# Transformer blocks with differential attention, retention, mLSTM, banded attention and feed-forward layers

A Trainium2 kernel in raw Bass, and a series of changes to it. Each change is traced through the code, then its result is given.

Weight chunks stream through the two slots of `RAW`; the scalar engine copies each into a rounded high part `WH`, and the vector engine subtracts to get the low part `WL`. Activations are split the same way into `XH` and `XL` or pairs of `FR` slots, and a product of split operands is taken as three matmuls into one of eight PSUM banks. `make_plan` fixes the order of steps, tiles and chunk releases, and five engine programs follow this plan, each in its own queue. Nothing but semaphores orders the engines: each count stands for a number of finished instructions or DMAs, and `Prog.wait_ge` emits a wait only when the value exceeds what that engine has already waited for.

## The inputs

The reference program's inputs, by name, type and shape:

~~~text
x: float32 [1, 512, 1024]
norm_w: float32 [1, 1024]
w_in: float32 [1, 1024, 3584]
q_norm_w: float32 [1, 64]
k_norm_w: float32 [1, 64]
lambda_q1: float32 [1, 64]
lambda_k1: float32 [1, 64]
lambda_q2: float32 [1, 64]
lambda_k2: float32 [1, 64]
subln_w: float32 [1, 128]
ret_decay_fwd: float32 [1, 4]
ret_decay_bwd: float32 [1, 4]
w_out: float32 [1, 1024, 1024]
positions_2: int32 [1, 512]
norm_mix_w_2: float32 [2, 1024]
norm_ffn_w_2: float32 [2, 1024]
norm_final_w_2: float32 [1024]
mlstm_w_in_2: float32 [1, 1024, 3088]
mlstm_b_gate_2: float32 [1, 16]
mlstm_norm_w_2: float32 [1, 1024]
mlstm_w_out_2: float32 [1, 1024, 1024]
attn_w_in_2: float32 [1, 1024, 1536]
attn_sink_2: float32 [1, 16]
attn_w_out_2: float32 [1, 1024, 1024]
ffn_w_in_2: float32 [2, 1024, 5632]
ffn_w_out_2: float32 [2, 2816, 1024]
~~~

## The kernel

This version passes the check below. Parts that the changes do not touch are left out, as marked.

~~~python
import concourse.bass as bass
from concourse import mybir
ALU = mybir.AluOpType
ACT = mybir.ActivationFunctionType
F32 = mybir.dt.float32
F32R = mybir.dt.float32r
I32 = mybir.dt.int32
AX_X = mybir.AxisListType.X
S = 512
D = 1024
KT = 8
EPS = 1e-6
NEG = -1e30
LAMBDA_INIT = 0.8 - 0.6 * 1.0
SLOPES = [2.0 ** (-8.0 * (i + 1) / 4) for i in range(4)]
FH = 11
MAGIC = 12582912.0
NFR, NFT, NSC = 25, 12, 1200
C_N1, C_MIX0, C_MIX1, C_FFN0, C_FFN1, C_FIN, C_MLN = 0, 8, 16, 24, 32, 40, 48
C_QN, C_KN, C_SUB, C_BG = 56, 57, 58, 59
C_LAM, C_DEC, C_SINK, NSMALL = 60, 316, 324, 340
K_ID, K_TF, K_TB, K_BAND, K_PERM, K_GS, K_FREQ, K_SGN, NCONST = (
    0, 128, 256, 384, 768, 896, 898, 899, 900)
GROUPS = ((0, 1), (1, 2), (2, 4), (4, 6), (6, 8))
B_ORDER = ("a0", "a1", "q0", "g0", "q1", "g1", "q2", "q3", "v0", "v1", "r0", "r1", "g2", "g3")
M_ORDER = ("q0", "v0", "g0", "q1", "g1", "V1", "w2", "q2", "g2", "q3", "v3", "g3")
A_ORDER = (("k", 0, 0), ("q", 0, 2), ("v", 0, 1), ("q", 1, 3), ("q", 2, 4), ("q", 3, 5))
FREED = {"va": "vout", "vr": "vout", "mv": "vout", "av": "vout", "q": "qk1", "g": "gev", "r": "rt", "mq": "mqt",
         "mk": "mkl", "mg": "mgev", "rope": "rope1", "o": "xadd", "fg": "fg", "fu": "fu", "dn": "xadd"}
SHIFT = {
# ... lines 31 to 77 left out
    def __init__(self, e, sems):
        self.e, self.sems, self.met = e, sems, {}
    def wait_ge(self, name, value):
        if value > self.met.get(name, 0):
            self.met[name] = value
            self.e.wait_ge(self.sems[name], value)
class Tile:
    def __init__(self, kind, i, j, u, bank, base, after):
        self.kind, self.i, self.j, self.u, self.bank, self.base, self.after = kind, i, j, u, bank, base, after
class Plan:
    def __init__(self):
        self.chunks, self.split, self.tiles, self.freed, self.bank = [], {}, [], {}, {}
        self.steps, self.begin, self.release, self.group = [], {}, {}, {}
        self.misc, self.places = {}, {}
    def chunk(self, ap, nk, width):
        self.chunks.append((ap, nk, width))
    def wl(self, j, k):
        if j < 2:
            return 2 * next(g for g, (a, b) in enumerate(GROUPS) if a <= k < b) + j + 1
        return self.split[j, k // 2]
    def read(self, j):
        return 9 + j if j < 2 else max(self.split[j, p] for p in range((self.chunks[j][1] + 1) // 2))
    def tile(self, kind, i, j, u, bank, base):
        t = Tile(kind, i, j, u, bank, base, self.bank.get(bank))
        self.freed[FREED[kind]] = n = self.freed.get(FREED[kind], 0) + 1
        t.freed = self.bank[bank] = (FREED[kind], n)
        self.tiles.append(t)
        return len(self.tiles) - 1
# ... lines 106 to 113 left out
    def ev(self, *units):
        self.steps[-1][1].extend(units)
    def side(self, at, *units):
        for u in units:
            self.places[u] = at + SHIFT.get(u, 0)
    def free(self, j, p):
        if j < 2:
            return 0
        same = self.chunks[j][1:] == self.chunks[j - 2][1:] == (8, 256)
        last = (self.chunks[j - 2][1] + 1) // 2 - 1
        return self.release[j - 2, p if same else last]
    def fm(self, kind, i, j, u, bank, base):
        t = self.tile(kind, i, j, u, bank, base)
        for s in range(4):
            n = self.step(("fm", t, s), [j], s if u == 1 or kind == "mg" else None)
        self.tiles[t].done = n
        return t
# ... lines 131 to 153 left out
def make_plan(A):
    P = Plan()
# ... lines 156 to 178 left out
    t0 = [P.tile("va", i, 0, i, i, 0) for i in range(4)]
# ... lines 180 to 188 left out
    for c in B_ORDER[2:]:
# ... lines 190 to 194 left out
        if c == "v0":
            for i in range(4):
                t = P.tile("vr", i, j, i, bank, 0)
# ... lines 198 to 240 left out
    def out_stage(base, j, banks):
        m0, n = len(P.steps), len(banks)
        ts = [P.tile("o", d, j + d // 2, d % 2, banks[d], base) for d in range(n)]
# ... lines 244 to 249 left out
        for d in range(n, 8):
            t = P.tile("o", d, j + d // 2, d % 2, (0, 1, 2, 3)[(d - n + (2 if n == 3 else 0)) % 4], base)
# ... lines 252 to 281 left out
    for c in M_ORDER:
# ... lines 283 to 287 left out
        if c == "V1":
            for i in range(4):
                t = P.tile("mv", (1, i), j, i, bank, 8)
# ... lines 291 to 294 left out
        elif c[0] == "v":
            for i in range(4):
                t = P.tile("mv", (n, i), j, i, bank, 8)
# ... lines 298 to 340 left out
    def ffn(l, j, base):
        bank = 0
        for half in range(2):
# ... lines 344 to 363 left out
            for dp in range(4):
# ... lines 365 to 367 left out
                ts = [P.tile("dn", (l, half, 2 * dp + u), j, u, bank + u, base) for u in range(2)]
# ... lines 369 to 383 left out
    for kind, pr, _ in A_ORDER:
        marka[kind, pr] = len(P.steps)
        if kind == "v":
            for i in range(4):
                t = P.tile("av", i, j, i, bank, 24)
# ... lines 389 to 426 left out
def blocks_kernel(nc, A, out):
    P = make_plan(A)
    units = P.units()
    chunks, tiles, wl = P.chunks, P.tiles, P.wl
    def sb(name, shape, dt=F32):
        return nc.alloc_sbuf_tensor(name, shape, dt)
    XT = sb("XT", [128, KT, S])
    XH = sb("XH", [128, KT, S], F32R)
    XL = sb("XL", [128, KT, S], F32R)
    RB = sb("RB", [128, S])
    ACC = sb("ACC", [128, S])
    RAW = sb("RAW", [128, 2, 2048])
    WH = sb("WH", [128, 2, 2048], F32R)
    WL = sb("WL", [128, 2, 2048], F32R)
    CO = sb("CO", [128, NCONST])
    SM = sb("SM", [128, NSMALL])
    G = sb("G", [128, KT, S])
    at, _ = nc.bump_sbuf(4 * 4 * 258 * 4)
    VF = nc.alloc_sbuf_tensor_at("VF", [128, 4 * 4 * 258], F32, offset=at)
    at, _ = nc.bump_sbuf(NFR * S * 4)
    FR = nc.alloc_sbuf_tensor_at("FR", [128, NFR, S], F32R, offset=at)
    FP = nc.alloc_sbuf_tensor_at("FP", [128, NFR, S], F32, offset=at)
    FT = sb("FT", [128, NFT, S])
    STR = sb("STR", [128, 896])
    ONE = sb("ONE", [128, 128])
    MH = sb("MH", [128, 32])
    SC = sb("SC", [128, NSC])
    PS = nc.alloc_psum_tensor("PS", [128, 8, 512], F32)
    ROWS = nc.dram_tensor("rows", (64, S), F32, kind="Internal").ap()
    class Sems(dict):
        def __missing__(self, name):
            self[name] = nc.alloc_semaphore("s_" + name)
            return self[name]
    sems = Sems()
    used = [0]
    def col(n=1):
        used[0] += n
        assert used[0] <= NSC
        return SC[:, used[0] - n:used[0]]
    IDN = CO[:, K_ID:K_ID + 128]
    GS2 = CO[:, K_GS:K_GS + 2]
    VT = VF[:, 0:4096].rearrange("p (a i n) -> p a i n", a=2, i=4)
    VM = VF[:, :].rearrange("p (s i n) -> p s i n", s=4, i=4)
    VA = VF[:, 0:1024].rearrange("p (i n) -> p i n", i=4)
    DIST = FP[:, 16:19, :].rearrange("p a n -> p (a n)")
    DECAY = [STR, FP[:, 19:21, :].rearrange("p a n -> p (a n)")]
    PT = VF[:, 1024:4096].rearrange("p (x n) -> p x n", n=384)
# ... lines 474 to 488 left out
    def qk_slot(x):
        return 4 * (x // 2 % 3) + 2 * (x % 2)
    RQ_SLOT = {(0, 0): 4, (0, 1): 6, (1, 0): 8, (1, 1): 10}
    PROD = (21, 22, 23, 24, 0, 1)
    MIX = ((12, 13, 14, 15, 2, 3, 16, 17, 4, 5, 6, 7, 8, 9, 10, 11),
           (22, 23, 4, 5, 6, 7, 8, 9, 10, 11, 24, 12, 13, 14, 0, 1),
           (20, 21, 22, 23, 4, 5, 6, 7, 8, 9, 10, 11, 12, 13, 14, 15))
    def mix_slot(k):
        m = MIX[k // 8]
        return m[2 * (k % 8)], m[2 * (k % 8) + 1]
    def m_slot(hd, u):
        return 4 * (hd % 3) + 2 * u
    def a_slot(x):
        return 2 * x
    def gt_slot(hd, n):
        return 12 + 5 * (hd % 2) + n
    def hid_slot(f):
        return 2 * (f % FH), 2 * (f % FH) + 1
    def w_of(W, j, k, c):
        wdt = chunks[j][2]
        return W[:, j % 2, k * wdt + c.start:k * wdt + c.stop]
    def both(W, k):
        return W[:, 0:2, 256 * k:256 * k + 256]
    def c128(i):
        return slice(128 * i, 128 * i + 128)
    def free_mix(p, k):
# ... lines 515 to 525 left out
    def tensor_program(e):
        p = Prog(e, sems)
        def mm(o, l, r, start, stop):
            return e.matmul(o, l, r, start=start, stop=stop, skip_group_check=True)
        def mm3(o, L, R, start, stop):
            mm(o, L[0], R[0], start, False)
            mm(o, L[0], R[1], False, False)
            return mm(o, L[1], R[0], False, stop)
        def pair3(o, L, R):
            for i, j in ((0, 0), (0, 1), (1, 0)):
                t = [mm(o[u], L[u][i], R[u][j], i + j == 0, i == 1) for u in range(2)]
            return t
        def cols(b, src, one, width, first=True):
            for i in range(4):
                t = mm(PS[:, b, width * i:width * i + width], src(i), one, True, True)
            return t
        def turn(b, src):
            for i in range(4):
                t = e.transpose(PS[:, b, c128(i)], src(i), IDN)
            return t
        def spread(b, rc):
            return turn(b, lambda i: rc[:, i:i + 1].to_broadcast([128, 128]))
        def bank_free(t):
            if tiles[t].after is not None:
                p.wait_ge(*tiles[t].after)
        def vf(k):
            if k == 0:
                p.wait_ge("one", 1)
                for i in range(14):
                    mm(PS[:, 7, 0:128], ONE[:, :], ONE[:, :], True, True)
            p.wait_ge("wl", max(wl(0, k), wl(1, k)))
            p.wait_ge("xl", k + 1)
            for i in range(4):
                t = mm3(PS[:, i, :], (XH[:, k, c128(i)], XL[:, k, c128(i)]), (both(WH, k), both(WL, k)), k == 0, k == KT - 1)
            t.then_inc(sems["su"], 1)
        def fm(t, s):
            T = tiles[t]
            c = slice(128 * T.u, 128 * T.u + 128)
            if s == 0:
                bank_free(t)
            for k in (2 * s, 2 * s + 1):
                p.wait_ge("wl", wl(T.j, k))
                p.wait_ge("xl", T.base + k + 1)
                m = mm3(PS[:, T.bank, :], (w_of(WH, T.j, k, c), w_of(WL, T.j, k, c)), (XH[:, k, :], XL[:, k, :]),
                        k == 0, k == KT - 1)
            m.then_inc(sems["su"], 1)
        def tm2(t, s):
            T = tiles[t]
            if s == 0:
                bank_free(t)
            for k in (2 * s, 2 * s + 1):
                p.wait_ge("wl", wl(T.j, k))
                p.wait_ge("wl", wl(T.j + 1, k))
                m = mm3(PS[:, T.bank, :], (XH[:, k, c128(T.u)], XL[:, k, c128(T.u)]), (both(WH, k), both(WL, k)),
                        k == 0, k == KT - 1)
            m.then_inc(sems["su"], 1)
        def tm(t, s):
            T = tiles[t]
            if s == 0:
                bank_free(t)
            w = slice(0, 256)
            for k in range(4 * s, 4 * s + 4):
                p.wait_ge("wl", wl(T.j, k))
                m = mm3(PS[:, T.bank, w], (XH[:, k, c128(T.u)], XL[:, k, c128(T.u)]),
                        (w_of(WH, T.j, k, w), w_of(WL, T.j, k, w)), k == 0, k == KT - 1)
            m.then_inc(sems["su"], 1)
        def mixed(t, k):
            T = tiles[t]
            c = slice(128 * T.u, 128 * T.u + 128)
            h, l = mix_slot(T.base + k)
            return mm3(PS[:, T.bank, :], (w_of(WH, T.j, k, c), w_of(WL, T.j, k, c)), (FR[:, h, :], FR[:, l, :]),
                       k == 0, k == KT - 1)
        def o1(every, ts, k):
            base = tiles[ts[0]].base
            if k == 0:
                p.wait_ge(*{0: ("scev", 48), 8: ("pg", 32), 16: ("mdv", P.misc["nb", 3] + 1)}[base])
                for t in every:
                    bank_free(t)
            p.wait_ge("mxl", base + k + 1)
            p.wait_ge("wl", wl(tiles[every[0]].j, k))
            p.wait_ge("wl", wl(tiles[every[0]].j + 1, k))
            for t in ts:
                m = mixed(t, k)
            m.then_inc(sems["su"], 1)
        def outs(t, s):
            if s == 0:
                bank_free(t)
                if tiles[t].base == 16:
                    p.wait_ge("scev", 112)
            for k in (2 * s, 2 * s + 1):
                p.wait_ge("wl", wl(tiles[t].j, k))
                m = mixed(t, k)
            m.then_inc(sems["su"], 1)
        def dn(t, a, s):
            T = tiles[t]
            l, half, d = T.i
            c = slice(128 * T.u, 128 * T.u + 128)
            if a == 0 and s == 0:
                bank_free(t)
            for k in (2 * s, 2 * s + 1):
                if k < 6 - a:
                    f = 6 * a + k
                    h, lo = hid_slot(f)
                    p.wait_ge("wl", wl(T.j + a, k))
                    p.wait_ge("fhl", 22 * l + FH * half + f + 1)
                    m = mm3(PS[:, T.bank, :], (w_of(WH, T.j + a, k, c), w_of(WL, T.j + a, k, c)),
                            (FR[:, h, :], FR[:, lo, :]), f == 0, f == FH - 1)
            m.then_inc(sems["su"], 1)
        def free_misc(u):
            p.wait_ge("mdv", P.misc[u])
        def norm_col(n):
            u = "nc", n
            p.wait_ge("acc", 7 * n + 7)
            p.wait_ge("one", 1)
            free_misc(u)
            cols(7, lambda i: ACC[:, c128(i)], ONE[:, 0:1], 1).then_inc(sems["mpe"], 1)
        def norm_bcast(n):
            p.wait_ge("rc", n + 1)
            p.wait_ge("co", 16)
            free_misc(("nb", n))
            spread(7, rcol[n]).then_inc(sems["mpe"], 1)
        def qk2(x):
            p.wait_ge("qk1", x + 1)
            free_misc(("qk2", x))
            cols(7, lambda i: FT[:, 2 + x % 2, c128(i)], GS2, 2).then_inc(sems["mpe"], 1)
        def qk3(x):
            p.wait_ge("q2n", x + 1)
            free_misc(("qk3", x))
            turn(7, lambda i: FT[:, 2 + x % 2, c128(i)]).then_inc(sems["mpe"], 1)
        def hc(g):
            p.wait_ge("hsq", g + 1)
            free_misc(("hc", g))
            cols(7, lambda i: FT[:, 10 + g % 2, c128(i)], ONE[:, 0:1], 1).then_inc(sems["mpe"], 1)
        def hs(g):
            p.wait_ge("hp", g + 1)
            free_misc(("hs", g))
            spread(7, h_p[g]).then_inc(sems["mpe"], 1)
# ... lines 663 to 671 left out
        def tn(n):
            p.wait_ge("wt", n + 1)
            p.wait_ge("tnev", n)
            turn(4, lambda i: FT[:, 4 + n % 3, c128(i)]).then_inc(sems["tn"], 1)
        def pv(hd):
            p.wait_ge("tnev", 4 * hd + 4)
# ... lines 678 to 707 left out
        def pa(hd, kt):
            n = 4 * hd + kt
            p.wait_ge("mql", hd + 1)
            p.wait_ge("mkl", hd + 1)
            p.wait_ge("pg", 2 * n - 2)
            q, k = m_slot(hd, 0), m_slot(hd, 1)
            mm3(PS[:, 2 + n % 2, :], (FR[:, k, c128(kt)], FR[:, k + 1, c128(kt)]), (FR[:, q, :], FR[:, q + 1, :]),
                True, True).then_inc(sems["ap"], 1)
        def op(hd, i):
            n = 4 * hd + i
            p.wait_ge("pg", 8 * hd + 8)
            p.wait_ge("vout", (12, 16, 16, 20)[hd])
            p.wait_ge("opev", n)
# ... lines 721 to 766 left out
        def last():
            j = len(chunks) - 2
            def tile(th, u, ks):
                c, b = slice(256 * th, 256 * th + 256), 4 + 2 * th + u
                for f in ks:
                    a, k = divmod(f, 6)
                    h, lo = hid_slot(f)
                    cc = slice(u * 128, u * 128 + 128)
                    p.wait_ge("wl", wl(j + a, k))
                    t = mm3(PS[:, b, 0:256], (w_of(WH, j + a, k, cc), w_of(WL, j + a, k, cc)), (FR[:, h, c], FR[:, lo, c]),
                            f == 0, f == FH - 1)
# ... lines 778 to 788 left out
            def spread_out(th):
                p.wait_ge("fino", th + 1)
                for i in range(2):
                    t = e.transpose(PS[:, 2 * th, 128 + 128 * i:256 + 128 * i], f_rc[th][:, i:i + 1].to_broadcast([128, 128]), IDN)
                t.then_inc(sems["c2"], 1)
# ... lines 794 to 819 left out
    def scalar_program(e):
        p = Prog(e, sems)
        def act(o, i, f, scale=1.0, bias=None, accum=None):
# ... lines 823 to 826 left out
            return e.activation(o, i, f, scale=scale, bias=bias, accum_out=accum)
        def copy(o, i, scale=1.0):
            return act(o, i, ACT.Copy, scale=scale)
        def w_parts(j, q):
            nk, wdt = chunks[j][1:]
            r = slice(2 * q * wdt, min(2 * q + 2, nk) * wdt)
            p.wait_ge(f"wd{j % 2}", 16 * (j // 2))
            p.wait_ge("su", P.free(j, q))
            copy(WH[:, j % 2, r], RAW[:, j % 2, r]).then_inc(sems["wh"], 1)
        def high(s, d, wcol):
            copy(XH[:, d, :], XT[:, d, :], scale=SM[:, wcol + d:wcol + d + 1]).then_inc(sems["xh"], 1)
        def square(s, d):
            if d == 0:
                if s:
                    p.wait_ge("mpe", P.misc["nc", s - 1] + 1)
                act(ACC[:, :], XT[:, d, :], ACT.Square).then_inc(sems["sq"], 1)
            else:
                p.wait_ge("acc", 7 * s + d - 2)
                act(FT[:, 8 + d % 2, :], XT[:, d, :], ACT.Square).then_inc(sems["sq"], 1)
        def prologue():
            e.dma_start(SM[:, 0:8], A["small"][:, 0:8]).then_inc(sems["n1"], 16)
            for n in range(2):
                cut = slice(256 * GROUPS[n][0], 256 * GROUPS[n][1])
                e.dma_start(RAW[:, 0, cut], chunks[0][0][:, cut]).then_inc(sems[f"u{n}"], 16)
            p.wait_ge("n1", 16)
            for n, (a, b) in enumerate(GROUPS):
                cut = slice(256 * a, 256 * b)
                p.wait_ge(f"u{n}", 16)
                copy(WH[:, 0, cut], RAW[:, 0, cut]).then_inc(sems["wh"], 1)
                if n:
                    p.wait_ge(f"x{n}", 16)
                    high(0, a, C_N1)
                p.wait_ge(f"v{n}", 16)
                copy(WH[:, 1, cut], RAW[:, 1, cut]).then_inc(sems["wh"], 1)
                if not n:
                    p.wait_ge(f"x{n}", 16)
                    high(0, a, C_N1)
                if b - a == 2:
                    high(0, a + 1, C_N1)
            for d in range(KT):
                square(0, d)
        def ev(t):
            T = tiles[t]
            b, s = PS[:, T.bank, :], T.base // 8
            if T.kind in ("va", "vr"):
                p.wait_ge("su", T.done)
                p.wait_ge("rc", 1)
                copy(VT[:, T.kind == "vr", T.i, :], b, scale=rcol[0][:, T.i:T.i + 1]).then_inc(sems["vout"], 1)
            elif T.kind == "mv":
                hd, i = T.i
                p.wait_ge("su", T.done)
                p.wait_ge("rc", 2)
                p.wait_ge("msv", 1)
                for m in range(2 if hd == 1 else 1):
                    o = copy(VM[:, hd + m, i, 0:256], PS[:, T.bank, 256 * m:256 * m + 256], scale=rcol[1][:, i:i + 1])
                    o.then_inc(sems["mvh" if hd == 1 and m == 0 else "vout"], 1)
            elif T.kind == "av":
                p.wait_ge("su", T.done)
                p.wait_ge("rc", 4)
                p.wait_ge("op", 32)
                copy(VA[:, T.i, :], PS[:, T.bank, 0:256], scale=rcol[3][:, T.i:T.i + 1]).then_inc(sems["vout"], 1)
            elif T.kind == "q":
                p.wait_ge("su", T.done)
                p.wait_ge("qkl", T.i - 1)
                copy(FT[:, T.i % 2, :], b)
# ... lines 892 to 895 left out
            elif T.kind == "r":
                n = 2 * T.i[0] + T.i[1]
                p.wait_ge("rt", n + 1)
                p.wait_ge("scev", 24 if T.i[0] else 16)
                copy(FR[:, RQ_SLOT[T.i], :], FT[:, n % 2, :]).then_inc(sems["rth"], 1)
            elif T.kind == "mq":
                hd = T.i // 2
                p.wait_ge("mqt", hd + 1)
                p.wait_ge("ap", 4 * hd - 8)
                copy(FR[:, m_slot(hd, 0), :], FT[:, 10 + hd % 2, :]).then_inc(sems["mqh"], 1)
            elif T.kind == "mk":
                hd = T.i // 2
                p.wait_ge("su", T.done)
                p.wait_ge("ap", 4 * hd - 8)
                copy(FR[:, m_slot(hd, 1), :], b).then_inc(sems["mkh"], 1)
            elif T.kind == "rope":
                p.wait_ge("su", T.done)
                p.wait_ge("ropr", T.i - 1)
                copy(FT[:, 2 + T.i % 2, :], b, scale=1.0 if T.i < 2 else -0.125).then_inc(sems["rope1"], 1)
            elif T.kind == "o":
                p.wait_ge(*T.freed)
# ... lines 917 to 930 left out
            elif T.kind == "fu":
                n = T.i + 22 * (T.base == 32)
                p.wait_ge("fm", n + 1)
                copy(FR[:, hid_slot(T.i)[0], :], FT[:, 2 + n % 2, :]).then_inc(sems["fhh"], 1)
        def small():
            p.wait_ge("lsa", 1)
            act(lam_e[0], lam_l[0], ACT.Exp)
            act(lam_e[1], lam_l[1], ACT.Exp).then_inc(sems["lse"], 1)
            soft(0, ls[2], ls[1], ls[5], ls[3])
        def soft(n, y, ax, w, u):
            p.wait_ge("lsm", n + 1)
            act(y, ax, ACT.Exp, scale=-1.0).then_inc(sems["lsy"], 1)
            p.wait_ge("lsu", n + 1)
            act(w, u, ACT.Ln).then_inc(sems["lsw"], 1)
        def qk3(x):
            p.wait_ge("mdv", P.misc["qk3", x] + 1)
            p.wait_ge("sc", 8 * (x // 2 - 3) + 8)
            copy(FR[:, qk_slot(x), :], FT[:, x % 2, :]).then_inc(sems["qkh"], 1)
        def sc(n):
            for m in range(2):
                p.wait_ge("scev", 2 * n + m + 1)
                s = FT[:, (4, 7)[m] + n % 3, :]
                act(s, s, ACT.Exp, scale=-1.0, bias=d_nm[n % 4][:, m:m + 1], accum=d_sm[n % 4][:, m:m + 1]).then_inc(sems["exs"], 1)
        def tn(n):
            p.wait_ge("tn", n + 1)
            p.wait_ge("pv", n // 4)
            copy(FP[:, 12 + n % 4, :], PS[:, 4, :]).then_inc(sems["tnev"], 1)
        def head_square(g, b):
            if g >= 2:
                p.wait_ge("mpe", P.misc["hc", g - 2] + 1)
            act(FT[:, 10 + g % 2, :], PS[:, b, :], ACT.Square).then_inc(sems["hsq"], 1)
        def pv(hd):
            p.wait_ge("pv", hd + 1)
            head_square(hd, 5)
# ... lines 965 to 976 left out
        def mix(k):
            free_mix(p, k)
            copy(FR[:, mix_slot(k)[0], :], G[:, k % 8, :]).then_inc(sems["mxh"], 1)
        def gt(n):
            F = lambda i: FT[:, i, :]
# ... lines 982 to 986 left out
        def pa(hd, kt):
            n = 4 * hd + kt
            p.wait_ge("acol", 1)
            for d in range(2):
# ... lines 991 to 994 left out
                if rest.stop > rest.start:
                    p.wait_ge("pg", 2 * (n - 2) + d + 1)
                    act(x[:, rest], FT[:, 8 + d, rest], ACT.Exp, bias=a)
                p.wait_ge("pt", 2 * n + d + 1)
                act(x[:, c128(kt)], x[:, c128(kt)], ACT.Exp).then_inc(sems["pex"], 1)
        def op(hd, i):
            n = 4 * hd + i
            p.wait_ge("opev", n + 1)
            x = FT[:, 4 + n % 4, :]
            act(x[:, 256:512], x[:, 0:256], ACT.Square, accum=o_ss[n % 4]).then_inc(sems["osq"], 1)
        def rr(x):
            p.wait_ge("ropd", x + 1)
            copy(FR[:, a_slot(x), :], FT[:, 2 + x % 2, :]).then_inc(sems["rh"], 1)
        def width(n):
            qb = n // 2 % 4
            return 128 * (min(qb + 2, 4) - max(qb - 1, 0))
# ... lines 1011 to 1017 left out
        def a3(n):
            w = width(n)
            for u in range(2):
                p.wait_ge("at", 2 * n + u + 1)
                p.wait_ge("ap4", n // 2 - 1)
                copy(PT[:, 4 * (n // 2 % 2) + 2 * u + n % 2, 0:w], PS[:, 4 + u, 0:w]).then_inc(sems["a3"], 1)
        def a4(n):
            pr, qb = n // 8, n // 2 % 4
            p.wait_ge("ap4", n // 2 + 1)
            p.wait_ge("mxl", 16)
            copy(G[:, 2 * pr:2 * pr + 2, c128(qb)], PS[:, 6, 0:256].rearrange("p (g n) -> p g n", g=2)).then_inc(sems["a4"], 1)
        def tab(n):
            if n == 9:
# ... lines 1031 to 1034 left out
        def last():
            cw = lambda d: SM[:, C_FIN + d:C_FIN + d + 1]
            p.wait_ge("mxl", 24)
            for d in range(6):
                copy(G[:, d, :], XT[:, d, :], scale=cw(d)).then_inc(sems["fin6"], 1)
            for n, (th, u) in enumerate(((0, 0), (0, 1), (1, 0), (1, 1))):
                c = slice(256 * th, 256 * th + 256)
                p.wait_ge("finx", n + 1)
                act(FT[:, 8 + u, c], XT[:, 6 + u, c], ACT.Square).then_inc(sems["finq"], 1)
                copy(G[:, 6 + u, c], XT[:, 6 + u, c], scale=cw(6 + u)).then_inc(sems["finm"], 1)
        steps = {"w": w_parts, "ev": ev, "small": small, "qk3": qk3, "sc": sc, "tn": tn, "pv": pv, "rv": rv, "dc": dc, "mix": mix,
                 "gt": gt, "pa": pa, "op": op, "rr": rr, "a2": a2, "a3": a3, "a4": a4, "tab": tab, "last": last}
# ... lines 1047 to 1050 left out
    def vector_program(e):
        p = Prog(e, sems)
        steps_done = [0]
        def tt(o, a, b, op):
            return e.tensor_tensor(o, a, b, op)
        def ts(o, a, s1, op0, s2=None, op1=None):
            return e.tensor_scalar(o, a, s1, None, op0) if op1 is None else e.tensor_scalar(o, a, s1, s2, op0, op1)
        def stt(o, a, s, b, op0, op1):
            return e.scalar_tensor_tensor(out=o, in0=a, scalar=s, in1=b, op0=op0, op1=op1)
        def link(ins):
            steps_done[0] += 1
            ins.then_inc(sems["dvc"], 1)
        def linked():
            p.wait_ge("dvc", steps_done[0])
        def w_parts(j, q):
            nk, wdt = chunks[j][1:]
            r = slice(2 * q * wdt, min(2 * q + 2, nk) * wdt)
            p.wait_ge("wh", P.split[j, q])
            tt(WL[:, j % 2, r], RAW[:, j % 2, r], WH[:, j % 2, r].bitcast(F32), ALU.subtract).then_inc(sems["wl"], 1)
        def low(s, d, wcol):
            p.wait_ge("xh", 8 * s + d + 1)
            stt(XL[:, d, :], XT[:, d, :], SM[:, wcol + d:wcol + d + 1], XH[:, d, :].bitcast(F32), ALU.mult,
                ALU.subtract).then_inc(sems["xl"], 1)
        def square_sum(s, d):
            if d:
                p.wait_ge("sq", 8 * s + d + 1)
                p.wait_ge("acc", 7 * s + d - 1)
                tt(ACC[:, :], ACC[:, :], FT[:, 8 + d % 2, :], ALU.add).then_inc(sems["acc"], 1)
        def prologue():
            e.memset(ONE[:, :], 1.0).then_inc(sems["one"], 1)
            for n, (a, b) in enumerate(GROUPS):
                cut = slice(256 * a, 256 * b)
                p.wait_ge("wh", 2 * n + 1)
                tt(WL[:, 0, cut], RAW[:, 0, cut], WH[:, 0, cut].bitcast(F32), ALU.subtract).then_inc(sems["wl"], 1)
                if n:
                    low(0, a, C_N1)
                p.wait_ge("wh", 2 * n + 2)
                tt(WL[:, 1, cut], RAW[:, 1, cut], WH[:, 1, cut].bitcast(F32), ALU.subtract).then_inc(sems["wl"], 1)
                if not n:
                    low(0, a, C_N1)
                if b - a == 2:
                    low(0, a + 1, C_N1)
            for d in range(KT):
                square_sum(0, d)
        def split_low(src, slot):
            return tt(FR[:, slot + 1, :], src, FR[:, slot, :].bitcast(F32), ALU.subtract)
        def rb(s):
            p.wait_ge("mdv", P.misc["nb", s] + 1)
        def ev(t):
            T = tiles[t]
            b, s = PS[:, T.bank, :], T.base // 8
            if T.kind == "g":
                rb(s)
                p.wait_ge("su", T.done)
                tt(G[:, T.i, :], b, RB[:, :], ALU.mult).then_inc(sems["gev"], 1)
            elif T.kind == "r":
                n = 2 * T.i[0] + T.i[1]
                p.wait_ge("su", T.done)
                p.wait_ge("rtl", n - 1)
                stt(FT[:, n % 2, :], b, 0.125 if T.i[0] else 1.0, RB[:, :], ALU.mult, ALU.mult).then_inc(sems["rt"], 1)
                p.wait_ge("rth", n + 1)
                split_low(FT[:, n % 2, :], RQ_SLOT[T.i]).then_inc(sems["rtl"], 1)
            elif T.kind == "mq":
                hd = T.i // 2
                rb(1)
                p.wait_ge("su", T.done)
                stt(FT[:, 10 + hd % 2, :], b, 128 ** -0.5, RB[:, :], ALU.mult, ALU.mult).then_inc(sems["mqt"], 1)
                p.wait_ge("mqh", hd + 1)
# ... lines 1119 to 1126 left out
            elif T.kind == "o":
                p.wait_ge("su", T.done)
                tt(XT[:, T.i, :], XT[:, T.i, :], b, ALU.add).then_inc(sems["xadd"], 1)
                n = (1, 2, 4)[s]
                low(n, T.i, (C_MIX0, C_FFN0, C_FFN1)[s])
                square_sum(n, T.i)
            elif T.kind == "dn":
                l, half, d = T.i
                p.wait_ge("su", T.done)
                tt(XT[:, d, :], XT[:, d, :], b, ALU.add).then_inc(sems["xadd"], 1)
                if half:
                    if l == 0:
                        low(3, d, C_MIX1)
                    square_sum(3 + 2 * l, d)
            elif T.kind == "fg":
                n = T.i + 22 * (T.base == 32)
                rb(s)
                p.wait_ge("su", T.done)
                p.wait_ge("fhl", n - 1)
                tt(FT[:, 2 + n % 2, :], b, RB[:, :], ALU.mult).then_inc(sems["fg"], 1)
            elif T.kind == "fu":
                n = T.i + 22 * (T.base == 32)
                p.wait_ge("su", T.done)
                p.wait_ge("fm", n - 1)
                tt(FT[:, 6 + n % 2, :], b, RB[:, :], ALU.mult).then_inc(sems["fu"], 1)
# ... lines 1152 to 1154 left out
        def fl(n):
            p.wait_ge("fhh", n + 1)
            h, l = hid_slot(n % 22)
            tt(FR[:, l, :], FT[:, 2 + n % 2, :], FR[:, h, :].bitcast(F32), ALU.subtract).then_inc(sems["fhl"], 1)
        def norm_col(n):
            p.wait_ge("mpe", P.misc["nc", n] + 1)
            ts(mcol[n], PS[:, 7, 0:4], 1.0 / D, ALU.mult, EPS, ALU.add).then_inc(sems["mdv"], 1)
        def norm_bcast(n):
            p.wait_ge("mpe", P.misc["nb", n] + 1)
            e.tensor_copy(RB[:, :], PS[:, 7, :]).then_inc(sems["mdv"], 1)
        def soft(n, o, x, tmp):
            nx, ax, y, u, v, w = tmp
            link(ts(nx, x, -1.0, ALU.mult))
            linked()
            tt(ax, x, nx, ALU.max).then_inc(sems["lsm"], 1)
            p.wait_ge("lsy", n + 1)
            ts(u, y, 1.0, ALU.add).then_inc(sems["lsu"], 1)
# ... lines 1172 to 1218 left out
        def qk3(x):
            hd, u = divmod(x, 2)
            w = w8[:, hd:hd + 1] if u == 0 else SM[:, C_KN:C_KN + 1]
            p.wait_ge("mpe", P.misc["qk3", x] + 1)
            stt(FT[:, x % 2, :], FT[:, x % 2, :], w, PS[:, 7, :], ALU.mult, ALU.mult).then_inc(sems["mdv"], 1)
        def qk4(x):
            p.wait_ge("qkh", x + 1)
            split_low(FT[:, x % 2, :], qk_slot(x)).then_inc(sems["qkl"], 1)
# ... lines 1227 to 1254 left out
        def pv(hd):
            head_scale(hd, 5)
        def hc(g):
            p.wait_ge("mpe", P.misc["hc", g] + 1)
            ts(h_m[g], PS[:, 7, 0:4], 1.0 / 128, ALU.mult, EPS, ALU.add).then_inc(sems["mdv"], 1)
        def hs(g):
            p.wait_ge("mpe", P.misc["hs", g] + 1)
            p.wait_ge("hn", g + 1)
            tt(G[:, g, :], G[:, g, :], PS[:, 7, :], ALU.mult).then_inc(sems["mdv"], 1)
# ... lines 1264 to 1273 left out
        def rv(n):
            u, kt = divmod(n, 4)
            if kt == 3:
                for m in range(2):
                    head_scale(4 + 2 * u + m, 5 + m)
# ... lines 1279 to 1288 left out
        def mix(k):
            p.wait_ge("mxh", k + 1)
            h, l = mix_slot(k)
            tt(FR[:, l, :], G[:, k % 8, :], FR[:, h, :].bitcast(F32), ALU.subtract).then_inc(sems["mxl"], 1)
        def gs(g):
            p.wait_ge("gact", 8 + g + 1)
            ts(G[:, g, :], G[:, g, :], SM[:, C_MLN + g:C_MLN + g + 1], ALU.mult).then_inc(sems["gsc"], 1)
        def gt(n):
            F = lambda i: FT[:, i, :]
# ... lines 1298 to 1304 left out
            elif n == 1:
                linked()
                link(ts(F(1), F(0), -1.0, ALU.mult))
                linked()
                tt(F(2), F(0), F(1), ALU.max).then_inc(sems["lsm"], 1)
            elif n == 2:
                p.wait_ge("lsy", 2)
# ... lines 1312 to 1330 left out
            elif n == 6:
                p.wait_ge("gt0", 1)
                link(e.tensor_tensor_scan(M[0:32, :], Aa[0:32, :], Aa[0:32, :], 0.0, ALU.max, ALU.max))
            elif n == 7:
                link(e.tensor_tensor_scan(M[32:64, ::-1], Aa[32:64, ::-1], Aa[32:64, ::-1], 0.0, ALU.max, ALU.max))
                linked()
                ts(NM[0:64, :], M[0:64, :], -1.0, ALU.mult).then_inc(sems["gtn"], 1)
                tt(m[0:64, :], B[0:64, :], M[0:64, :], ALU.add).then_inc(sems["gtm"], 1)
            elif n == 9:
                p.wait_ge("gtr", 1)
                e.tensor_copy(acol, PS[:, 6, 0:256])
                e.tensor_copy(ecol, PS[:, 6, 256:512]).then_inc(sems["acol"], 1)
        def pa(hd, kt):
            n = 4 * hd + kt
            p.wait_ge("acol", 1)
            for d in range(2):
                p.wait_ge(f"nm{d}", 16 * (hd + 1))
                a = acol[:, kt * 64 + 32 * d + hd:kt * 64 + 32 * d + hd + 1]
                p.wait_ge("pg", 2 * (n - 2) + d + 1)
                tri = CO[:, K_TF:K_TF + 128] if d == 0 else CO[:, K_TB:K_TB + 128]
                stt(FT[:, 2 * (n % 2) + d, c128(kt)], FT[:, 8 + d, c128(kt)], a, tri, ALU.add, ALU.add).then_inc(sems["pt"], 1)
        def pb(hd, kt):
            n = 4 * hd + kt
            p.wait_ge("ap", n + 1)
            p.wait_ge("op", 8 * (hd - 1))
            for d in range(2):
                p.wait_ge("pex", 2 * n + d + 1)
                w = slice(128 * kt, 512) if d == 0 else slice(0, 128 * kt + 128)
                stt(FP[:, gt_slot(hd, kt + d), w], FT[:, 2 * (n % 2) + d, w], rcol[1][:, kt:kt + 1], PS[:, 2 + n % 2, w],
                    ALU.mult, ALU.mult).then_inc(sems["pg"], 1)
        def op(hd, i):
            n = 4 * hd + i
            q = n % 4
            p.wait_ge("op", 2 * n + 2)
            for d in range(2):
                ts(o_ng[q][:, d:d + 1], PS[:, 4 + d, 256:257], -1.0, ALU.mult)
            link(ts(o_dn[q][:, 0:1], PS[:, 4, 256:257], 0.0, ALU.add))
# ... lines 1368 to 1379 left out
        def on(hd, i):
            n = 4 * hd + i
            p.wait_ge("osq", n + 1)
            ts(o_me[n % 4], o_ss[n % 4], 1.0 / 256, ALU.mult, EPS, ALU.add).then_inc(sems["ome"], 1)
        def om(hd, i):
            n = 4 * hd + i
            p.wait_ge("onp", n + 1)
            x = FT[:, 4 + n % 4, 0:256]
            ts(x, x, o_pw[n % 4], ALU.mult).then_inc(sems["om"], 1)
# ... lines 1389 to 1394 left out
        def tab(n):
            F = lambda i: FT[:, 8 + i, :]
# ... lines 1397 to 1402 left out
            elif n == 1:
                ts(F(0), F(0), CO[:, K_FREQ:K_FREQ + 1], ALU.mult).then_inc(sems["tabd"], 1)
            elif n == 2:
                ts(F(1), F(0), 0.15915494309189535, ALU.mult, MAGIC, ALU.add).then_inc(sems["tabd"], 1)
# ... lines 1407 to 1410 left out
            elif n == 7:
                ts(F(0), F(0), 3.1415925, ALU.min, -3.1415925, ALU.max).then_inc(sems["tabd"], 1)
            elif n == 11:
                p.wait_ge("taba", 1)
# ... lines 1415 to 1434 left out
        def rr(x):
            p.wait_ge("rh", x + 1)
            split_low(FT[:, 2 + x % 2, :], a_slot(x)).then_inc(sems["ropr"], 1)
# ... lines 1438 to 1465 left out
            def add(th, u):
                n = 2 * th + u
                x = XT[:, 6 + u, half[th]]
                p.wait_ge("last", (1, 2, 3, 4)[n])
                tt(x, x, PS[:, 4 + n, 0:256], ALU.add).then_inc(sems["finx"], 1)
            def scale(th):
                p.wait_ge("c1", th + 1)
                ts(f_m[th], PS[:, 2 * th, 0:2], 1.0 / D, ALU.mult, EPS, ALU.add).then_inc(sems["finc"], 1)
# ... lines 1474 to 1499 left out
    def gpsimd_program(e):
        p = Prog(e, sems)
        def rpow(o, i, n):
            return e.tensor_tensor(o, i, MH[:, 0:n], ALU.pow)
        def norm_col(n):
            p.wait_ge("mdv", P.misc["nc", n] + 1)
            rpow(rcol[n], mcol[n], 4).then_inc(sems["rc"], 1)
        def qk2(x):
            p.wait_ge("q2e", x + 1)
            rpow(q_p[x % 2], q_e[x % 2], 8).then_inc(sems["q2p"], 1)
        def hc(g):
            p.wait_ge("mdv", P.misc["hc", g] + 1)
            rpow(h_p[g], h_m[g], 4).then_inc(sems["hp"], 1)
        def on(hd, i):
            n = 4 * hd + i
            p.wait_ge("ome", n + 1)
            rpow(o_pw[n % 4], o_me[n % 4], 1).then_inc(sems["onp"], 1)
        def a1(n):
            pr, qb, g = n // 8, n // 2 % 4, n % 2
            w = 128 * (min(qb + 2, 4) - max(qb - 1, 0))
            p.wait_ge("ropd", 1)
            p.wait_ge("at", 2 * n - 4)
            p.wait_ge("scev", 48 + 1)
            for u in range(2):
                hq = (2 * (pr // 2) + u) * 4 + (pr % 2) * 2 + g
                e.tensor_copy(FT[:, 6 + 2 * (n % 3) + u, w:w + 1], nsk[:, hq:hq + 1]).then_inc(sems["snk"], 1)
        def last():
            for th in range(2):
                p.wait_ge("finc", th + 1)
                rpow(f_rc[th], f_m[th], 2).then_inc(sems["fino"], 1)
        e.memset(MH[:, :], -0.5).then_inc(sems["mh"], 1)
        p.wait_ge("mh", 1)
        steps = {"nc": norm_col, "qk2": qk2, "hc": hc, "on": on, "a1": a1, "last": last}
        for u in units:
            if u[0] in steps:
                steps[u[0]](*u[1:])
    def sync_program(e):
        p = Prog(e, sems)
        def load_weights(j):
            ap, nk, wdt = chunks[j]
            p.wait_ge("wl", P.read(j - 2))
            e.dma_start(RAW[:, j % 2, 0:nk * wdt], ap).then_inc(sems[f"wd{j % 2}"], 16)
        def prologue():
            for n, (a, b) in enumerate(GROUPS):
                cut = slice(256 * a, 256 * b)
                e.dma_start(XT[:, a:b, :], xv[:, a:b, :]).then_inc(sems[f"x{n}"], 16)
                if n >= 2:
                    e.dma_start(RAW[:, 0, cut], chunks[0][0][:, cut]).then_inc(sems[f"u{n}"], 16)
                e.dma_start(RAW[:, 1, cut], chunks[1][0][:, cut]).then_inc(sems[f"v{n}"], 16)
            e.dma_start(SM[:, 8:NSMALL], A["small"][:, 8:NSMALL]).then_inc(sems["sm"], 16)
            e.dma_start(CO[:, :], A["const"]).then_inc(sems["co"], 16)
        def w_parts(j, q):
            nxt = j + 1
            if q == 0 and nxt < len(chunks):
                load_weights(nxt)
        def strips():
            e.dma_start(STR[:, :], A["dist"][:, 0:896]).then_inc(sems["st0"], 16)
            e.dma_start(DIST[:, 0:1152], A["dist"]).then_inc(sems["st1"], 16)
        def gt(n):
            if n == 8:
                p.wait_ge("gtn", 1)
                e.dma_start(ROWS, FT[0:64, 4, :]).then_inc(sems["rows"], 16)
# ... lines 1562 to 1568 left out
        def tab(n):
            if n == 0:
                e.dma_start(FT[:, 11, :].bitcast(I32), A["pos"]).then_inc(sems["pos"], 16)
        def ev(t):
            T = tiles[t]
# ... lines 1574 to 1598 left out
        def _(e):
            sync_program(e)
        @block.scalar
        def _(e):
            scalar_program(e)
        @block.vector
        def _(e):
            vector_program(e)
        @block.gpsimd
        def _(e):
            gpsimd_program(e)
        @block.tensor
        def _(e):
            tensor_program(e)
def lay_out(inputs):
# ... lines 1614 to 1616 left out
    def pack(w, blocks):
        w = w.reshape(w.shape[0] // 128, 128, w.shape[1] // 128, 128)[:, :, blocks, :]
        k, p, n, c = w.shape
        w = w.reshape(k, p, n // 2, 2, c).transpose(2, 1, 0, 3, 4)
        return np.ascontiguousarray(w).reshape(n // 2, p, k * 256)
# ... lines 1622 to 1648 left out
    def col(w):
        return w.reshape(-1, 128).T
    def rep(w):
        return np.broadcast_to(w.reshape(1, -1), (128, w.size))
    small = np.concatenate([
        col(a["norm_w"][0]), col(a["norm_mix_w_2"][0]), col(a["norm_mix_w_2"][1]), col(a["norm_ffn_w_2"][0]),
        col(a["norm_ffn_w_2"][1]), col(a["norm_final_w_2"]), col(a["mlstm_norm_w_2"][0]),
        np.tile(a["q_norm_w"][0], 2)[:, None], np.tile(a["k_norm_w"][0], 2)[:, None], a["subln_w"][0][:, None],
# ... lines 1657 to 1669 left out
    freq = np.tile(inv, 4)[:, None]
# ... lines 1671 to 1694 left out
def kernel(**inputs):
# ... lines 1696 to 1702 left out
    for name, a in arrays.items():
        aps[name] = nc.dram_tensor("in_" + name, a.shape, _mybir.dt.from_np(a.dtype), kind="ExternalInput").ap()
    out = nc.dram_tensor("out_0", (D, S), _mybir.dt.float32, kind="ExternalOutput").ap()
# ... lines 1706 to 1709 left out
~~~

## The check

Each version is built for the chip and then run in the instruction-level simulator with its race detector on. The run must end, and the outputs must be finite and agree with the reference within bounds. A version can fail by a data race (a PSUM bank conflict among them), a semaphore race, a deadlock, NaN or inf, wrong values, a read of memory that it has not written, or a refusal by the build. The simulator fills memory that was never written with NaN and refuses most reads of bytes that still belong to an earlier tile.

## Change 1, to the kernel above

~~~diff
--- before.py
+++ after.py
@@ -449,6 +449,7 @@
     FT = sb("FT", [128, NFT, S])
     STR = sb("STR", [128, 896])
     ONE = sb("ONE", [128, 128])
+    TINY = sb("TINY", [128, 1])
     MH = sb("MH", [128, 32])
     SC = sb("SC", [128, NSC])
     PS = nc.alloc_psum_tensor("PS", [128, 8, 512], F32)
@@ -553,6 +554,18 @@
                 p.wait_ge("one", 1)
                 for i in range(14):
                     mm(PS[:, 7, 0:128], ONE[:, :], ONE[:, :], True, True)
+                p.wait_ge("wh", 2)
+                p.wait_ge("xh", 1)
+                for i in range(4):
+                    mm(PS[:, i, :], XH[:, 0, c128(i)], both(WH, 0), True, False)
+                p.wait_ge("wl", max(wl(0, 0), wl(1, 0)))
+                for i in range(4):
+                    mm(PS[:, i, :], XH[:, 0, c128(i)], both(WL, 0), False, False)
+                p.wait_ge("xl", 1)
+                for i in range(4):
+                    t = mm(PS[:, i, :], XL[:, 0, c128(i)], both(WH, 0), False, False)
+                t.then_inc(sems["su"], 1)
+                return
             p.wait_ge("wl", max(wl(0, k), wl(1, k)))
             p.wait_ge("xl", k + 1)
             for i in range(4):
@@ -848,6 +861,8 @@
             for n in range(2):
                 cut = slice(256 * GROUPS[n][0], 256 * GROUPS[n][1])
                 e.dma_start(RAW[:, 0, cut], chunks[0][0][:, cut]).then_inc(sems[f"u{n}"], 16)
+            p.wait_ge("one", 1)
+            copy(TINY[:, :], ONE[:, 0:1])
             p.wait_ge("n1", 16)
             for n, (a, b) in enumerate(GROUPS):
                 cut = slice(256 * a, 256 * b)
@@ -855,12 +870,11 @@
                 copy(WH[:, 0, cut], RAW[:, 0, cut]).then_inc(sems["wh"], 1)
                 if n:
                     p.wait_ge(f"x{n}", 16)
+                    if n == 1:
+                        p.wait_ge("xh", 1)
                     high(0, a, C_N1)
                 p.wait_ge(f"v{n}", 16)
                 copy(WH[:, 1, cut], RAW[:, 1, cut]).then_inc(sems["wh"], 1)
-                if not n:
-                    p.wait_ge(f"x{n}", 16)
-                    high(0, a, C_N1)
                 if b - a == 2:
                     high(0, a + 1, C_N1)
             for d in range(KT):
@@ -1078,6 +1092,9 @@
                 tt(ACC[:, :], ACC[:, :], FT[:, 8 + d % 2, :], ALU.add).then_inc(sems["acc"], 1)
         def prologue():
             e.memset(ONE[:, :], 1.0).then_inc(sems["one"], 1)
+            p.wait_ge("n1", 16)
+            p.wait_ge("x0", 16)
+            ts(XH[:, 0, :], XT[:, 0, :], SM[:, C_N1:C_N1 + 1], ALU.mult).then_inc(sems["xh"], 1)
             for n, (a, b) in enumerate(GROUPS):
                 cut = slice(256 * a, 256 * b)
                 p.wait_ge("wh", 2 * n + 1)
~~~

The change moves the first scaled column `XH[:, 0, :]` from the scalar to the vector engine, regroups the `k == 0` matmuls of `vf` by operand, and adds a scalar copy into `TINY`. Two things are to be checked: whether each count of `xh`, raised by two engines, names one written column, and whether each regrouped matmul reads only operands that its preceding waits cover.

The vector's `ts` into `XH[:, 0, :]` waits `n1` 16 and `x0` 16, which cover its `SM` column and `XT[:, 0, :]`, and raises `xh` to 1. The scalar engine's first `high` is now column 1, with `p.wait_ge("xh", 1)` in front of it. Only the vector can satisfy that wait, so columns 1 to 7 bring counts 2 to 8 in order, and `low` at `8 * s + d + 1` names column `d`. The same wait puts `square(0, 0)`, a reader of `XT[:, 0, :]`, behind `x0`.

In `vf(0)`, `wh` 2 stands for the scalar copies into columns 0:256 of both `WH` slots, which are `both(WH, 0)`, and `xh` 1 for the stationary column. The second four matmuls wait for `max(wl(0, 0), wl(1, 0))` = 2, both subtractions into `WL`. The third four wait for `xl` 1, which is `low(0, 0)`. Banks 0 to 3 each start once and accumulate twice, the same three products, and `su` still rises once. The `TINY` copy waits `one`, raised by the first instruction of the vector's prologue, which waits for nothing.

Verdict: it passes the check.

Result: the version passed the check.

## Change 2, on top of change 1

~~~diff
--- before.py
+++ after.py
@@ -861,8 +861,6 @@
             for n in range(2):
                 cut = slice(256 * GROUPS[n][0], 256 * GROUPS[n][1])
                 e.dma_start(RAW[:, 0, cut], chunks[0][0][:, cut]).then_inc(sems[f"u{n}"], 16)
-            p.wait_ge("one", 1)
-            copy(TINY[:, :], ONE[:, 0:1])
             p.wait_ge("n1", 16)
             for n, (a, b) in enumerate(GROUPS):
                 cut = slice(256 * a, 256 * b)
~~~

The change removes the scalar engine's early wait on `one` and its copy of `ONE[:, 0:1]` into `TINY`, leaving `TINY` allocated. Two things are to be checked: whether no instruction reads `TINY`, and whether every later scalar instruction has its operands ordered by its own waits, without relying on the removed wait on `one`.

`TINY` enters with the version it starts from, whose diff names it twice: the allocation and the copy removed here. No line of the kernel above can name it, so the buffer stays allocated with neither writer nor reader.

The removed `p.wait_ge("one", 1)` ordered the scalar engine behind one vector instruction, the memset of `ONE`, first in the vector's prologue; the operand it served was `ONE[:, 0:1]` of the copy. The prologue's other operands have their own counts. `RAW[:, 0, cut]` is covered by `u{n}` and `RAW[:, 1, cut]` by `v{n}`. The `SM` columns are covered by `n1`, and `XT` columns 1 to 7 by `x1` to `x4`. `XT[:, 0, :]`, read in `square(0, 0)`, is covered by `p.wait_ge("xh", 1)` at `n == 1`, since the vector's `ts` raises that count only after its own wait on `x0`. The wait also leaves `xh` 1 to the vector alone, so the counts keep their columns. The tensor engine, which does read `ONE`, waits for `one` itself in `vf(0)`.

Verdict: it passes the check.

Result: the version passed the check.

## Change 3, on top of change 1

~~~diff
--- before.py
+++ after.py
@@ -1092,9 +1092,6 @@
                 tt(ACC[:, :], ACC[:, :], FT[:, 8 + d % 2, :], ALU.add).then_inc(sems["acc"], 1)
         def prologue():
             e.memset(ONE[:, :], 1.0).then_inc(sems["one"], 1)
-            p.wait_ge("n1", 16)
-            p.wait_ge("x0", 16)
-            ts(XH[:, 0, :], XT[:, 0, :], SM[:, C_N1:C_N1 + 1], ALU.mult).then_inc(sems["xh"], 1)
             for n, (a, b) in enumerate(GROUPS):
                 cut = slice(256 * a, 256 * b)
                 p.wait_ge("wh", 2 * n + 1)
@@ -1363,7 +1360,6 @@
             for d in range(2):
                 p.wait_ge(f"nm{d}", 16 * (hd + 1))
                 a = acol[:, kt * 64 + 32 * d + hd:kt * 64 + 32 * d + hd + 1]
-                p.wait_ge("pg", 2 * (n - 2) + d + 1)
                 tri = CO[:, K_TF:K_TF + 128] if d == 0 else CO[:, K_TB:K_TB + 128]
                 stt(FT[:, 2 * (n % 2) + d, c128(kt)], FT[:, 8 + d, c128(kt)], a, tri, ALU.add, ALU.add).then_inc(sems["pt"], 1)
         def pb(hd, kt):
~~~

The change removes the vector prologue's `ts` into `XH[:, 0, :]` with its two waits, and the wait on `pg` in the vector engine's `pa`. Two things are to be checked: whether the read by `pb` for `n - 2` is ordered before `pa` rewrites its `FT` slot, and whether some instruction writes `XH[:, 0, :]` and raises `xh` to 1 for the engines awaiting it.

`pa` writes `FT[:, 2 * (n % 2) + d, c128(kt)]`, a slot that `pb` reads for n - 2; that read ends with `pg` 2(n - 2) + d + 1, the very value the removed line waited for. The `stt` loses its order behind the read, which is a fault. It lies behind the prologue in the vector queue, so it counts only if the prologue ends.

In group 0 the scalar engine makes its two `WH` copies, `wh` 2, and runs no `high`. In group 1 it makes one more copy, `wh` 3, waits `x1`, then stops at `p.wait_ge("xh", 1)`. The first `high`, column 1, stands behind that wait. The vector engine passes `wh` 1 and 2, raises `wl` to 2 and stops in `low(0, 0)` at `xh` 1. The tensor engine passes `wh` 2 in `vf(0)` and stops at `xh` 1.

Nothing in the prologues writes `XH[:, 0, :]` any more, and every `high` that could raise `xh` from 0 is queued behind the scalar engine's own wait. The sync engine's next load waits for `wl` 9, which stays at 2. No engine can move.

Verdict: it deadlocks.

Result: the version deadlocked.

~~~text
DeadlockException: Deadlock detected!
simulate(): machine quiescent with 65 timeline(s) still parked — deadlock:
  core 0 I-2510: parked on SemWait { wait: SyncWait { sync_type: semaphore, id: 138, ant_name: Some("s_xh"), wait_mode: sem_ge_imm, wait_value: Some(1), wait_reg: None }, receive_overhead_ns: 7 }
  core 0 I-2512: parked on DeviceAcquire { device: Engine { engine: DVE, component: WAIT_STAGE }, role: OTHER, parts: DeviceParts { mask: 65535, mode: 0 } }
  core 0 I-2514: parked on DeviceAcquire { device: Engine { engine: DVE, component: WAIT_STAGE }, role: OTHER, parts: DeviceParts { mask: 65535, mode: 0 } }
  core 0 I-2516: parked on DeviceAcquire { device: Engine { engine: DVE, component: WAIT_STAGE }, role: OTHER, parts: DeviceParts { mask: 65535, mode: 0 } }
[cut]
~~~
